# A change to a kernel

A Trainium2 kernel in Tile. Each change is traced through the code before it is run; then its result is given, and at the end why.

## The inputs

From the reference program:

~~~python
D_MODEL = 1024
BATCH = 1
SEQ = 1024
DEPTH = 1
N_MIXERS = 4
EPS = 1e-6
POOL_WINDOWS = (2, 4, 8, 16)
POOL_GROUP = D_MODEL // len(POOL_WINDOWS)
S5_GROUP = 16
S5_GROUPS = D_MODEL // S5_GROUP
S5_STATE = 64
S5_DT_MIN = 1e-3
S5_DT_MAX = 1e-1
LRU_WIDTH = D_MODEL
LRU_BLOCKS = 4
LRU_BLOCK = LRU_WIDTH // LRU_BLOCKS
LRU_CONV = 4
LRU_C = 8.0
SB_HEADS = 16
SB_HEAD_DIM = D_MODEL // SB_HEADS
SB_Q_BLOCK = 128
FFN_HIDDEN = 2816
FFN_CONV = 3
kernel_name = "interleaved_pool_s5_rglru_stickbreak_trunk"
~~~

The reference program's inputs, by name, type and shape:

~~~text
x: float32 [1, 1024, 1024]
norm_mix_g: float32 [1, 1024]
norm_ffn_g: float32 [1, 1024]
pool_w: float32 [1, 4, 256, 256]
pool_b: float32 [1, 1024]
pool_scale: float32 [1, 1024]
s5_lam_re: float32 [0, 64, 64]
s5_lam_im: float32 [0, 64, 64]
s5_log_dt: float32 [0, 64]
s5_b_re: float32 [0, 64, 64, 16]
s5_b_im: float32 [0, 64, 64, 16]
s5_c_re: float32 [0, 64, 16, 64]
s5_c_im: float32 [0, 64, 16, 64]
s5_d: float32 [0, 1024]
s5_w_out: float32 [0, 1024, 2048]
s5_b_out: float32 [0, 2048]
lru_w_in: float32 [0, 1024, 2048]
lru_conv_w: float32 [0, 4, 1024]
lru_conv_b: float32 [0, 1024]
lru_w_a: float32 [0, 4, 256, 256]
lru_b_a: float32 [0, 1024]
lru_w_x: float32 [0, 4, 256, 256]
lru_b_x: float32 [0, 1024]
lru_lam: float32 [0, 1024]
lru_w_out: float32 [0, 1024, 1024]
sb_w_qkv: float32 [0, 1024, 3072]
sb_q_g: float32 [0, 64]
sb_k_g: float32 [0, 64]
sb_w_o: float32 [0, 1024, 1024]
ffn_w_in: float32 [1, 1024, 5632]
ffn_conv_w: float32 [1, 3, 5632]
ffn_conv_b: float32 [1, 5632]
ffn_w_out: float32 [1, 2816, 1024]
~~~

## The kernel

This version passes the check below.

~~~python
from contextlib import ExitStack, nullcontext
import concourse.bass as bass
import concourse.tile as tile
from concourse import mybir
from concourse._compat import with_exitstack
F32 = mybir.dt.float32
F32R = mybir.dt.float32r
BF16 = mybir.dt.bfloat16
AF = mybir.ActivationFunctionType
ALU = mybir.AluOpType
PSUM = bass.MemoryType.PSUM
P = 128
S = 1024
D = 1024
F = 2816
NS = S // P
NK = D // P
NF = F // P
NG = 4
GRP = D // NG
WINDOWS = (2, 4, 8, 16)
HALO = 16
EPS = 1e-6
FOLD = 2 * D**0.5
CW, CB, GM = 0, 3 * 2 * NF, 4 * 2 * NF
GF = GM + NK
NPAR = GF + NK
WIDE = P + HALO
SHORT = P + HALO // 2
NSHORT = 2 * NG - 2
FAC = NG * WIDE // 2
ID = FAC + 2 * NG * HALO
BD = ID + P
NOPS_A = 3
XBUFS = 5
BY_DMA = 4
PAD = 24
NH = 512
HALVES = [slice(0, NH), slice(NH, D)]
NP2 = NF // 2
def woven(t):
    return t.rearrange("p (a b) -> p b a", a=2)
def apart(bank):
    return bank.rearrange("p (b a) -> p a b", a=2)
def halved(t, n=2):
    return t.rearrange("p (a b) -> p a b", a=n)
@with_exitstack
def trunk_kernel(ctx: ExitStack, tc: tile.TileContext, x, consts, par, rows, pool_w, w_in, w_out, out):
    nc = tc.nc
    const = ctx.enter_context(tc.tile_pool(name="const", bufs=1))
    dram = ctx.enter_context(tc.tile_pool(name="dram", bufs=1, space=bass.MemoryType.DRAM))
    ps_x = ctx.enter_context(tc.tile_pool(name="ps_x", bufs=2, space=PSUM))
    nop_a = ctx.enter_context(tc.tile_pool(name="nop_a", bufs=1))
    hls = ctx.enter_context(tc.tile_pool(name="hls", bufs=1))
    work = ctx.enter_context(tc.tile_pool(name="work", bufs=1, side="right"))
    mid = ExitStack()
    n2_pool = mid.enter_context(tc.tile_pool(name="n2_pool", bufs=1, side="right"))
    pre = ExitStack()
    pp = pre.enter_context(tc.tile_pool(name="pre", bufs=1))
    ps_p = pre.enter_context(tc.tile_pool(name="ps_p", bufs=3, space=PSUM))
    def bank2(name):
        return ps_p.tile([P, 2 * NH], F32, tag="ps", name=name)
    def raw_tile(name):
        return work.tile([P, 2, D], F32, tag="raw", name=name, bufs=2)
    def hl_tile(name):
        return hls.tile([P, 2, NH], F32R, tag="hl", name=name, bufs=7)
    def split(src, name, log=None):
        t = hl_tile(name)
        nc.scalar.activation(t[:, 0, :], src, AF.Copy)
        m = nc.vector.tensor_tensor(t[:, 1, :], src, t[:, 0, :].bitcast(F32), ALU.subtract)
        if log is not None:
            log.append(m.ins)
        return t
    xs = {}
    def load_x(j):
        if j < 2 or j >= 2 + XBUFS:
            xs[j] = hls.tile([P, D], F32, tag="hl", name=f"x{j}", bufs=7)
        else:
            xs[j] = pp.tile([P, D], F32, tag="x", name=f"x{j}", bufs=XBUFS)
        for cols in HALVES if j == 0 else [slice(0, D)]:
            nc.sync.dma_start(xs[j][:, cols], x[j * P : (j + 1) * P, cols])
    cst = pp.tile([P, BD], F32, tag="cst", name="cst")
    band = pp.tile([P, NG, WIDE], F32, tag="band", name="band")
    def affine(t, src, op, fill, base, pattern, step):
        nc.gpsimd.affine_select(out=t, in_=src, compare_op=op, fill=fill, base=base, pattern=pattern, channel_multiplier=step)
    rows_raw = raw_tile("rows_raw")
    scale = rows_raw[:, 0, :GRP]
    gain8 = rows_raw[:NK, 1, 2 * P : 3 * P]
    rows8, bias8 = (rows_raw[:NK, 1, i * NH : i * NH + 2 * P].rearrange("k (r p) -> k r p", p=P) for i in range(2))
    bias8 = bias8.bitcast(F32R)
    idle = work.tile([P, NH], BF16, tag="sum", name="idle", bufs=3)
    nc.gpsimd.memset(idle, 0.0)
    nc.vector.memset(scale, 0.0)
    eps_t = const.tile([P, 1], F32, tag="eps", name="eps_t")
    nc.vector.memset(eps_t, D * EPS)
    warm = pp.tile([P, 1], F32, tag="warm", name="warm")
    with tc.issue_after(nc.scalar.dma_start(scale[:NG, :], rows[0].rearrange("(g d) -> g d", d=GRP)).ins):
        nc.scalar.activation(warm, eps_t, AF.Sqrt)
    nc.gpsimd.dma_start(rows8, rows.rearrange("r (k p) -> k r p", p=P))
    pick = pp.tile([P, NG], F32, tag="pick", name="pick")
    nc.gpsimd.memset(pick, 0.0)
    affine(pick, pick, ALU.not_equal, 1.0, 0, [[1, NG]], -1)
    bias_hl = pp.tile([P, D], F32R, tag="bias_hl", name="bias_hl")
    nc.gpsimd.memset(bias_hl.bitcast(F32), 0.0)
    for g, w in enumerate(WINDOWS):
        m = band[:, g, :]
        nc.gpsimd.memset(m, FOLD / w)
        affine(m, m, ALU.is_ge, 0.0, 0, [[1, WIDE]], -1)
        affine(m, m, ALU.is_gt, 0.0, w, [[-1, WIDE]], 1)
        affine(m, m, ALU.not_equal, FOLD / w - FOLD, 0, [[1, WIDE]], -1)
    par_sb = const.tile([P, NPAR + PAD], F32, tag="par", name="par_sb")
    wp_raw = raw_tile("wp_raw").rearrange("p a (c d) -> p (a c) d", d=GRP)
    idle_ps = bank2("idle_ps")[:, :NH]
    def keep_warm(n):
        for _ in range(n):
            nc.tensor.matmul(idle_ps, idle[:, :P], idle, start=True, stop=True)
    keep_warm(7)
    load_x(0)
    nc.sync.dma_start(cst[:, :ID], consts[:, :ID])
    load_x(1)
    nc.sync.dma_start(par_sb[:, GM:NPAR], par[:, GM:])
    nc.sync.dma_start(cst[:, ID:], consts[:, ID:])
    for g in range(0, NG, 2):
        nc.sync.dma_start(wp_raw[:, 2 * g : 2 * g + 4, :], pool_w[g : g + 2].rearrange("g (k p) d -> p (g k) d", p=P))
    load_x(2)
    band0 = cst[:, :FAC].bitcast(BF16).rearrange("p (g s) -> p g s", s=WIDE)
    fac = cst[:, FAC:ID].rearrange("p (c t) -> p c t", t=HALO)
    ident = cst[:, ID:]
    marks = {}
    def rstd_of(src, name, halves=False):
        junk = pp.tile([P, D], BF16, tag="junk", name=f"junk_{name}")
        st = pp.tile([P, 8], F32, tag="st", name=f"st_{name}", bufs=8)
        part, first, ms, root, q, inv, half = (st[:, i : i + 1] for i in range(7))
        bias = eps_t
        if halves:
            bias = first
            nc.scalar.activation(junk[:, :NH], src[:, :NH], AF.Square, accum_out=half)
            nc.vector.tensor_scalar(first, half, D * EPS, None, op0=ALU.add)
            src, junk = src[:, NH:], junk[:, NH:]
        nc.scalar.activation(junk, src, AF.Square, accum_out=part)
        marks[name] = nc.scalar.activation(root, part, AF.Sqrt, bias=bias).ins
        nc.vector.tensor_scalar(ms, part, first if halves else D * EPS, None, op0=ALU.add)
        nc.vector.scalar_tensor_tensor(q, root, root, ms, op0=ALU.mult, op1=ALU.add)
        nc.vector.reciprocal(inv, q)
        return root, inv
    def normed(out, src, r):
        return nc.vector.tensor_scalar(out, src, r[0], r[1], op0=ALU.mult, op1=ALU.mult).ins
    bands, stats = {}, {}
    def mixer_norm(j):
        t = bands[j] = pp.tile([P, NG, WIDE], F32, tag="bandr", name=f"bandr{j}", bufs=2)
        for groups in [slice(0, 2), slice(2, 4)] if j == 0 else [slice(0, NG)]:
            marks[f"band{j}"] = normed(t[:, groups, :], (band if j else band0)[:, groups, :], stats[j])
    def slots(name):
        ps, last = bank2(name), ps_x.tile([P, NH], F32, tag="X", name=f"{name}x")
        return [
            halved(ps)[:, :, : NSHORT // 2 * SHORT].rearrange("p b (c t) -> p b c t", t=SHORT),
            last[:, : 2 * WIDE].rearrange("p (c t) -> p c t", t=WIDE),
        ]
    def parted(t, n):
        return t[:, :NSHORT, :n].rearrange("p (b c) t -> p b c t", b=2), t[:, NSHORT:, : min(2 * n, t.shape[2])]
    def windows(ps, src, weights, n):
        for c in range(NK):
            b, i = divmod(c, NSHORT // 2)
            o, cols = (ps[0][:, b, i], min(n, SHORT)) if c < NSHORT else (ps[1][:, c - NSHORT], n)
            m = nc.tensor.matmul(o[:, :cols], src[:, c * P : (c + 1) * P], weights[:, c // 2, :cols], start=True, stop=True)
        return m.ins
    ones = pp.tile([P, P], F32R, tag="ones", name="ones")
    nc.vector.memset(ones.bitcast(F32), 1.0)
    wps = pp.tile([P, 2 * NG, GRP], F32, tag="wps", name="wps")
    def scale_rows():
        ps = bank2("ps_scale")
        rows_b = [ps[:, g * GRP : (g + 1) * GRP] for g in range(NG)]
        for g in range(NG):
            marks["scale"] = nc.tensor.matmul(rows_b[g], pick[:, g : g + 1].to_broadcast([P, P]), scale, start=True, stop=True).ins
        return rows_b
    def mixer_weights(scale_b, chunks):
        for c in chunks:
            marks["wps"] = nc.vector.scalar_tensor_tensor(
                wps[:, c, :], scale_b[c // 2], par_sb[:, GM + c : GM + c + 1], wp_raw[:, c, :], op0=ALU.mult, op1=ALU.mult
            ).ins
    b8 = rows8[:, 1, :]
    bias_row = dram.tile([1, D], F32, tag="bias_row", name="bias_row")
    biased = {}
    def bias_spread():
        biased["tile"] = work.tile([P, D], F32, tag="ha", name="bias_b", bufs=1)
        nc.sync.dma_start(biased["tile"], bias_row.to_broadcast([P, D]))
    def bias_into(j):
        if j >= BY_DMA:
            biased[j] = nc.gpsimd.dma_start(xs[j], biased["tile"], accum_op=ALU.add).ins
    def pool_bias():
        marks["bias"] = nc.scalar.activation(bias8[:, 0, :], b8, AF.Copy).ins
        marks["bias_dve"] = nc.vector.tensor_tensor(bias8[:, 1, :], b8, bias8[:, 0, :].bitcast(F32), ALU.subtract).ins
        nc.gpsimd.dma_start(bias_row.rearrange("o (k p) -> (o k) p", p=P), b8)
        for l in range(2):
            m = nc.sync.dma_start(bias_hl[l : l + 1, :].bitcast(F32), bias8[:, l, :].bitcast(F32)).ins
        with tc.issue_after(m):
            for j in range(3, NS):
                load_x(j)
                if j == 4:
                    bias_spread()
            marks["loads"] = nc.sync.dma_start(par_sb[:, :GM], par[:, :GM]).ins
    def gain_rows():
        ps = ps_x.tile([P, NH], F32, tag="X", name="ps_gain")[:NK, :P]
        marks["gain_pe"] = nc.tensor.matmul(ps, par_sb[:, GF : GF + NK], ident, start=True, stop=True).ins
        marks["gain"] = nc.scalar.activation(
            gain8.rearrange("k (s a) -> k a s", a=2), ps.rearrange("k (a s) -> k a s", a=2), AF.Copy, scale=FOLD
        ).ins
        gain_row = dram.tile([1, D], F32, tag="gain_row", name="gain_row")
        nc.gpsimd.dma_start(gain_row.rearrange("o (k p) -> (o k) p", p=P), gain8)
        gain_b = pp.tile([P, D], F32, tag="gain_b", name="gain_b")
        marks["gain_load"] = nc.gpsimd.dma_start(gain_b, gain_row.to_broadcast([P, D])).ins
        return gain_b
    ds, gains = {}, []
    def mixer_window(j, ps=None):
        ps = slots(f"psd{j}") if ps is None else ps
        n = WIDE if j < NS - 1 else P
        marks[f"psd{j}"] = windows(ps, xs[j], bands.pop(j), n)
        dh = ds[j] = pp.tile([P, NK, WIDE], F32, tag="dh", name=f"dh{j}", bufs=2)
        if j == 0:
            more, op = fac, ALU.mult
        else:
            more, op = ds["halo"], ALU.add
        for o, m in zip(ps, parted(more, HALO if j == 0 else HALO // 2)):
            o = o[..., : m.shape[-1]]
            marks["first"] = nc.vector.tensor_tensor(o, o, m, op).ins
        for o, i in zip(parted(dh, min(n, SHORT)), ps):
            k = min(n, i.shape[-1])
            marks[f"dh{j}"] = nc.scalar.activation(o[..., :k], i[..., :k], AF.Copy).ins
        ds["halo"] = dh[:, :, P:]
    n2s = {}
    x1_dram = dram.tile([S, D], F32, tag="x1_dram", name="x1_dram")
    def mixer_out(j, stats=True):
        dh = ds.pop(j)
        ps = bank2(f"psy{j}")
        for c in range(NK):
            o = ps[:, c // 2 * GRP : (c // 2 + 1) * GRP]
            m = nc.tensor.matmul(
                o, dh[:, c, :P], wps[:, c, :], start=c % 4 == 0, stop=j >= BY_DMA and c % 4 == 3, skip_group_check=True
            )
        for h in range(0 if j >= BY_DMA else 2):
            cols = slice(h * NH, (h + 1) * NH)
            m = nc.tensor.matmul(ps[:, cols], ones, bias_hl[:, cols], start=False, stop=True, skip_group_check=True)
        marks[f"psy{j}"] = m.ins
        x1 = n2s[j] = xs.pop(j)
        marks[j] = nc.vector.tensor_tensor(x1, ps, x1, ALU.add).ins
        marks[f"x1_{j}"] = nc.sync.dma_start(x1_dram[j * P : (j + 1) * P, :], x1).ins
        if stats:
            mixer_out_stats(j)
    def mixer_out_stats(j):
        n2s[j] = (n2s[j], rstd_of(n2s[j], f"b{j}"))
    def ffn_norm(j):
        x1, r = n2s[j]
        n2 = n2s[j] = pp.tile([P, D], F32, tag="n2", name=f"n2_{j}", bufs=2)
        nc.vector.tensor_tensor(r[1], r[0], r[1], ALU.mult)
        marks[f"n{j}"] = nc.vector.scalar_tensor_tensor(n2, x1, r[1], gains[0], op0=ALU.mult, op1=ALU.mult).ins
    n2f = n2_pool.tile([P, NK, S], F32, tag="n2f", name="n2f")
    nops = {}
    def nop_tile(pool, name):
        return pool.tile([P, 2, 4, NH], F32R, tag="nop", name=name, bufs=NOPS_A if pool is nop_a else 7 - NOPS_A)
    for b in ("B11", "T1", "B21"):
        nops[b] = nop_tile(nop_a, b)
    def ffn_operand(j):
        n2 = n2s.pop(j)
        ps = bank2(f"pst{j}")
        for c in range(NK):
            nc.tensor.transpose(ps[:, c * P : (c + 1) * P], n2[:, c * P : (c + 1) * P], ident)
        ps3 = ps.rearrange("p (c a s) -> p c a s", c=NK, a=2)
        lo, hi = slice(0, 4), slice(4, 8)
        half, q = divmod(j, NS // 2)
        cols = slice(q * P // 2, (q + 1) * P // 2)
        here, first = (n2f[:, :, h * NH : (h + 1) * NH].rearrange("p c (a s) -> p c a s", a=2)[:, :, :, cols] for h in (half, 0))
        if half == 0:
            split_n(nops["B11"], ps3[:, lo], cols)
            split_n(nops["B21"], ps3[:, hi], cols)
            nc.scalar.activation(here, ps3, AF.Copy)
            return
        b11, b12, b22 = first[:, lo], ps3[:, lo], here[:, hi]
        nc.scalar.activation(b22, ps3[:, hi], AF.Copy)
        sub(b11, b11, b12)
        marks["T1"] = split_n(nops["T1"], b11, cols)
        sub(here[:, lo], b22, b12)
    def split_n(t, src, cols=None, ks=slice(None)):
        h, l = (t[:, i, ks] if cols is None else t[:, i].rearrange("p k (a s) -> p k a s", a=2)[:, :, :, cols] for i in range(2))
        hi = nc.scalar.activation(h, src, AF.Copy).ins
        return hi, nc.vector.tensor_tensor(l, src, h.bitcast(F32), ALU.subtract).ins
    order = [j + k * NP2 for j in range(NP2) for k in range(2)]
    raws, sums, aops = {}, {}, {}
    def load_in(n):
        raws[n] = raw_tile(f"win{n}")
        nc.sync.dma_start(raws[n], w_in[order[n]])
    def sub(out, a, b):
        nc.vector.tensor_tensor(out, a, b, ALU.subtract)
    def add(out, a, b):
        nc.vector.tensor_tensor(out, a, b, ALU.add)
    def tmp(name):
        return work.tile([P, NH], F32, tag="sum", name=name, bufs=3)
    def sums_in(n, *names):
        def more(out, a):
            nc.gpsimd.dma_start(out, a, accum_op=ALU.add)
        a11, a12, a21, a22 = (raws[n][:, i, k * NH : (k + 1) * NH] for i in range(2) for k in range(2))
        for name in names:
            if name == "load":
                s3 = sums[n, "S3"] = tmp(f"S3_{n}")
                with tc.issue_after(marks["loads" if n < 2 else f"x1_{NS - 1}"]):
                    nc.sync.dma_start(s3, w_in[order[n]][:, 0, :NH])
            elif name == "S3":
                more(sums[n, "S3"], a21)
            elif name == "S1":
                more(a21, a22)
            elif name == "S2":
                sums[n, "S2"] = a11
                more(a11, a21)
            else:
                sums[n, "S4"] = a12
                more(a12, a11)
    def prep_in(n, op):
        a11, a12, a21, a22 = (raws[n][:, i, k * NH : (k + 1) * NH] for i in range(2) for k in range(2))
        if op in ("S1", "S2") and (n, "S3") not in sums:
            s3 = sums[n, "S3"] = tmp(f"S3_{n}")
            add(s3, a11, a21)
            add(a21, a21, a22)
        if op in ("S2", "S4") and (n, "S2") not in sums:
            sums[n, "S2"] = a11
            add(a11, a21, a11)
        if op == "S4" and (n, "S4") not in sums:
            add(a12, a12, a11)
        if op == "S3":
            src = sums[n, "S3"]
        else:
            src = {"A11": a11, "A12": a12, "S1": a21, "A22": a22, "S2": a11, "S4": a12}[op]
        log = []
        aops[n, op] = split(src, f"{op}s_{n}", log)
        marks[op, n] = log[0]
        if op == "A22" and n + 2 < NF:
            load_in(n + 2)
            sums_in(n + 2, "load", "S3", "S1")
    def product(bank, a, b, opens):
        m = 0
        for k in range(4):
            ks = slice(k * P, (k + 1) * P)
            for i, l in ((0, 0), (0, 1), (1, 0)):
                nc.tensor.matmul(bank, a[:, i, ks], woven(b[:, l, k, :]), start=opens and m == 0, stop=m == 11, skip_group_check=not opens)
                m += 1
    STEPS = {
        "P1": ("A11", "B11", "X"), "P6": ("S2", "T2", "Y"), "P5": ("S1", "T1", "Z"), "P2": ("A12", "B21", "X"),
        "P7": ("S3", "T3", "Y"), "P3": ("S4", "B22", "Z"), "P4": ("A22", "T4", "Y"),
    }
    banks, hid = {}, {}
    def small(tag, name, bufs):
        return work.tile([P, NH], F32, tag=tag, name=name, bufs=bufs)
    def multiply(n, p):
        a, b, z = STEPS[p]
        opens = p in ("P1", "P6", "P5")
        if opens:
            pool = ps_x if z == "X" else ps_yz
            banks[n, z] = pool.tile([P, NH], F32, tag=z, name=f"{z}{n}")
        product(banks[n, z], aops.pop((n, a)), nops[b], opens)
    def step(n, p):
        a, b, z = STEPS[p]
        if (n, a) in aops:
            multiply(n, p)
        bank = banks[n, z]
        tt = nc.vector.tensor_tensor
        if p == "P1":
            hid[n, "q1"] = small("q1", f"q1_{n}", 2)
            nc.scalar.activation(hid[n, "q1"], bank, AF.Copy, scale=-1.0)
        elif p == "P2":
            hid[n, "a"] = work.tile([P, S], F32, tag="ha", name=f"ha{n}", bufs=1)
            nc.scalar.activation(hid[n, "a"][:, :NH], bank, AF.Copy)
        elif p == "P6":
            hid[n, "q2"] = tmp(f"q2_{n}") if n < 2 else late.tile([P, NH], F32, tag="q2", name=f"q2_{n}", bufs=2)
            marks[f"q2_{n}"] = tt(hid[n, "q2"], bank, hid[n, "q1"], ALU.subtract).ins
        elif p == "P5":
            hid[n, "r"] = left.tile([P, NH], F32, tag="r", name=f"r_{n}", bufs=2)
            tt(hid[n, "r"], hid[n, "q1"], bank, ALU.subtract)
        elif p == "P7":
            hid[n, "b"] = late.tile([P, S], F32, tag="hb", name=f"hb{n}", bufs=1)
            m = tt(hid[n, "b"][:, NH:], hid[n, "r"], bank, ALU.subtract).ins
            if n < 2:
                with tc.issue_after(m):
                    tt(hid[n, "a"][:, NH:], banks[n, "Z"], hid[n, "q2"], ALU.add)
                    for k in ((10, 11), (14,))[n]:
                        prep_event(k + LOOK)
        elif p == "P3":
            if n >= 2:
                tt(hid[n, "a"][:, NH:], bank, hid[n, "q2"], ALU.add)
        else:
            tt(hid[n, "b"][:, :NH], hid[n, "q1"], bank, ALU.subtract)
    def conv(src, f, kind):
        t = late.tile([P, S], F32, tag=kind, name=f"{kind}{f}", bufs=2)
        w = [par_sb[:, CW + 3 * f + i : CW + 3 * f + i + 1] for i in range(3)]
        nc.scalar.activation(t, src, AF.Identity, bias=par_sb[:, CB + f : CB + f + 1], scale=w[2])
        nc.vector.scalar_tensor_tensor(t[:, 1:], src[:, : S - 1], w[1], t[:, 1:], op0=ALU.mult, op1=ALU.add)
        nc.vector.scalar_tensor_tensor(t[:, 2:], src[:, : S - 2], w[0], t[:, 2:], op0=ALU.mult, op1=ALU.add)
        return t
    g_dram = [dram.tile([P, S], F32, tag=f"g{j}", name=f"g_dram{j}") for j in range(NF)]
    def gated(n):
        j = order[n]
        val = conv(hid[n, "a"], j, "val")
        gate = conv(hid[n, "b"], NF + j, "gate")
        nc.scalar.activation(gate, gate, AF.Silu)
        nc.vector.tensor_tensor(val, val, gate, ALU.mult)
        nc.sync.dma_start(g_dram[j], val)
    events = [(n, p) for p in ("P1", "P2") for n in range(2)]
    events += [(n, p) for p in ("P5", "P3") for n in range(2)] + [(n, p) for n, p in ((0, "P6"), (1, "P6"), (0, "P7"), (0, "P4"), (1, "P7"), (1, "P4"))]
    events += [(n, p) for n in range(2, NF) for p in STEPS]
    LOOK = 5
    def prep_event(k):
        if k < len(events):
            n, p = events[k]
            prep_in(n, STEPS[p][0])
    def event(k):
        if k >= 4 and k not in (9, 10, 11, 14):
            prep_event(k + LOOK)
        n, p = events[k]
        step(n, p)
        if p == "P4":
            gated(n)
    def stat(j):
        if j in xs and j not in stats:
            stats[j] = rstd_of(xs[j], f"a{j}", halves=j == 0)
    first = slots("psd0")
    scale_b = scale_rows()
    stat(0)
    mixer_norm(0)
    with tc.issue_after(marks["band0"]):
        nc.vector.tensor_tensor(b8, b8, rows8[:, 0, :], ALU.mult)
        stat(1)
    with tc.issue_after(marks["scale"]), tc.issue_after(marks["a1"]):
        mixer_window(0, first)
    with tc.issue_after(marks["first"]):
        mixer_norm(1)
    with tc.issue_after(marks["band1"]):
        mixer_weights(scale_b, range(1))
    with tc.issue_after(marks["dh0"]), tc.issue_after(marks["wps"]):
        pool_bias()
    with tc.issue_after(marks["bias_dve"]):
        mixer_weights(scale_b, range(1, 2 * NG))
    with tc.issue_after(marks["psd0"]), tc.issue_after(marks["bias"]):
        gains.append(gain_rows())
    with tc.issue_after(marks["gain"]), tc.issue_after(marks["wps"]):
        stat(2)
    with tc.issue_after(marks["gain_pe"]), tc.issue_after(marks["a2"]), tc.issue_after(marks["wps"]):
        mixer_window(1)
    with tc.issue_after(marks["first"]):
        mixer_norm(2)
    with tc.issue_after(marks["psd1"]), tc.issue_after(marks["band2"]), tc.issue_after(marks["dh1"]):
        mixer_out(0)
        stat(3)
    for j in range(2, NS + 4):
        if 2 < j < NS:
            mixer_norm(j)
        if j == 3:
            with tc.issue_after(marks["band3"]):
                ffn_norm(0)
        if 1 <= j - 1 < NS and j > 2:
            mixer_window(j - 1)
            bias_into(j - 1)
        if j == NS + 1:
            with tc.issue_after(marks[f"n{NS - 2}"]):
                prep_event(4)
        if 1 <= j - 2 < NS:
            with tc.issue_after(marks["S1", 0] if j == NS + 1 else marks[f"band{min(j, 4)}"]):
                mixer_out(j - 2)
        if 1 <= j - 2 < NS:
            ffn_norm(j - 2)
        if 0 <= j - 4 < NS:
            ffn_operand(j - 4)
        if j in (4, 6):
            load_in(j // 2 - 2)
            sums_in(j // 2 - 2, "load")
        if j == 4:
            sums_in(0, "S3")
        if j == 6:
            with tc.issue_after(biased[5]):
                sums_in(1, "S3")
                sums_in(0, "S1")
        if 6 <= j <= 8:
            with tc.issue_after(marks[j - 2]), tc.issue_after(marks[f"b{j - 3}"]):
                for k in {6: (0,), 7: (1, 2), 8: (3,)}[j]:
                    prep_event(k)
        if j == 7:
            with tc.issue_after(biased[6]):
                sums_in(0, "S2")
        if j == 8:
            with tc.issue_after(biased[7]):
                sums_in(1, "S1")
                sums_in(0, "S4")
                sums_in(1, "S2", "S4")
        if j in (8, 10, 11):
            event((8, 10, 11).index(j))
        stat(j + 1)
        stat(j + 2)
    pre.close()
    nop_b = ctx.enter_context(tc.tile_pool(name="nop_b", bufs=1))
    left = ctx.enter_context(tc.tile_pool(name="left", bufs=1))
    ps_yz = ctx.enter_context(tc.tile_pool(name="ps_yz", bufs=3, space=PSUM))
    for b in ("T2", "T3", "B22", "T4"):
        nops[b] = nop_tile(nop_b, b)
    for k in range(4, 4 + LOOK):
        if k != 4:
            with tc.issue_after(marks["T1"][1] if k == 8 else marks[NS - 1]), tc.issue_after(marks[f"b{NS - 1}"]):
                prep_event(k)
    s0, s1 = slice(0, NH), slice(NH, S)
    lo, hi = slice(0, 4), slice(4, 8)
    halves = [slice(0, 2), slice(2, 4)]
    t1, t3, b22, t4 = n2f[:, lo, s0], n2f[:, lo, s1], n2f[:, hi, s1], n2f[:, hi, s0]
    event(3)
    with tc.issue_after(marks["T1"][0]), tc.issue_after(marks["T1"][1]):
        event(4)
        for ks in halves:
            split_n(nops["B22"], b22[:, ks], ks=ks)
    event(5)
    event(6)
    for ks in halves:
        nc.vector.scalar_tensor_tensor(b22[:, ks], b22[:, ks], -1.0, t1[:, ks], op0=ALU.mult, op1=ALU.subtract)
        split_n(nops["T2"], b22[:, ks], ks=ks)
    event(7)
    prep_event(9 + LOOK)
    sums_in(2, "S2")
    event(8)
    for ks in halves:
        split_n(nops["T3"], t3[:, ks], ks=ks)
    event(9)
    for ks in halves:
        nc.vector.scalar_tensor_tensor(t4[:, ks], b22[:, ks], -1.0, t4[:, ks], op0=ALU.mult, op1=ALU.subtract)
        split_n(nops["T4"], t4[:, ks], ks=ks)
    mid.close()
    late_stack = ExitStack()
    late = late_stack.enter_context(tc.tile_pool(name="late", bufs=1, side="right"))
    event(10)
    multiply(2, "P1")
    for k in range(11, len(events)):
        event(k)
    late_stack.close()
    fin = ctx.enter_context(tc.tile_pool(name="fin", bufs=1, side="right"))
    free = []
    def take(name):
        if not free:
            take.n += 1
            if take.n <= 2:
                t = raw_tile(f"blk{take.n}").rearrange("p a (b s) -> p (a b) s", s=NH)
            elif take.n <= 9:
                pool = nop_a if take.n in (3, 5, 6) else nop_b
                t = pool.tile([P, 8, NH], F32, tag="nop", name=f"blk{take.n}", bufs=NOPS_A if pool is nop_a else 7 - NOPS_A)
            else:
                return work.tile([P, NH], F32, tag="q1", name=f"blk_{name}", bufs=2)
            free.extend(t[:, i, :] for i in range(t.shape[1]))
        return free.pop(0)
    take.n = 0
    s_half = (s0, s1)
    src = {
        "A11": lambda f: g_dram[f][:, s0], "A21": lambda f: g_dram[f][:, s1],
        "A12": lambda f: g_dram[f + NP2][:, s0], "A22": lambda f: g_dram[f + NP2][:, s1],
        "B11": lambda f: w_out[f * P : (f + 1) * P, s0], "B12": lambda f: w_out[f * P : (f + 1) * P, s1],
        "B21": lambda f: w_out[(f + NP2) * P : (f + NP2 + 1) * P, s0],
        "B22": lambda f: w_out[(f + NP2) * P : (f + NP2 + 1) * P, s1],
    }
    blk = {}
    def load_block(name, f):
        t = blk[name, f] = take(f"{name}_{f}")
        nc.sync.dma_start(t, src[name](f))
    streamed = {}
    def load_stream(name, f):
        load_stream.n += 1
        t = streamed[name, f] = fin.tile([P, NH], F32, tag="stream", name=f"{name}s_{f}", bufs=4) if load_stream.n % 3 else tmp(f"{name}s_{f}")
        nc.sync.dma_start(t, src[name](f))
    load_stream.n = 0
    def do_sum(name, f):
        a11, a21, a22, b11, b12, b22 = (blk.get((k, f)) for k in ("A11", "A21", "A22", "B11", "B12", "B22"))
        out, l, r, op = {
            "T1": (b11, b12, b11, sub), "S1": (a21, a21, a22, add), "S2": (a11, a21, a11, sub),
            "T2": (b11, b22, b11, sub), "T3": (b12, b22, b12, sub), "S3": (a21, a22, a11, sub),
        }[name]
        op(out, l, r)
    WHERE = {
        "P1": ("A11", "B11"), "P2": ("A12", "B21"), "P5": ("A21", "B11"), "P6": ("A11", "B11"),
        "P3": ("A12", "B22"), "P7": ("A21", "B12"), "P4": ("A22", "B21"),
    }
    def prep_out(p, f):
        l, r = (streamed.pop((k, f)) if k in ("A12", "B21") else blk[k, f] for k in WHERE[p])
        if p == "P3":
            sub(l, l, blk["A11", f])
        if p == "P4":
            sub(r, r, blk["B11", f])
        return split(l, f"oA{p}_{f}"), split(r, f"oB{p}_{f}", lasts)
    chains = {"P1": ("X", True), "P2": ("Y", True), "P5": ("X", True), "P6": ("Y", True), "P3": ("X", False), "P7": ("Y", False), "P4": ("X", True)}
    oevents = [(p, f) for p in chains for f in range(NP2)]
    obanks, oops, zs = {}, {}, {}
    def z_tile(name, i):
        return fin.tile([P, NH], F32, tag="z", name=f"{name}_{i}", bufs=12)
    chores, lasts, asked = [], [], {}
    def z_start(name, rows_, cols):
        def load(i):
            z = zs[name, i] = z_tile(name, i)
            r = rows_ * NH + i * P
            nc.sync.dma_start(z, x1_dram[r : r + P, s_half[cols]])
        def base(i):
            z = zs[name, i]
            add(z, z, zs["q1", i])
        chores.extend([(load, (0, 1)), (load, (2, 3))] + [(base, (i,)) for i in range(4)])
    def z_add(name, set_, rows_, cols, last, rest=None):
        banks_ = [obanks[set_, i] for i in range(4)]
        def go(i):
            parts = [(slice(0, NH // 2), banks_[i])]
            if rest is not None and i == 3:
                parts = [(slice(0, NH // 4), banks_[i][:, : NH // 2]), (slice(NH // 4, NH // 2), rest[:, : NH // 2])]
            for c, bank in parts:
                z = halved(zs[name, i])[:, :, c]
                add(z, apart(bank), z)
                if last:
                    r = rows_ * NH + i * P
                    nc.sync.dma_start(halved(out[r : r + P, s_half[cols]])[:, :, c], z)
        chores.extend((go, (i,)) for i in range(4))
    for f in range(NP2):
        load_block("A11", f)
        load_block("B11", f)
    todo = [("B12", f) for f in range(NP2)] + [(name, f) for f in range(NP2) for name in ("A21", "A22")] + [("B22", f) for f in range(NP2)]
    OLOOK, TAIL, STREAMS = 2, 3, 6
    SLOOK = OLOOK + STREAMS // 2 - 1
    NEEDS = {"P5": ("T1", "S1"), "P6": ("S2", "T2"), "P7": ("S3", "T3")}
    ahead = [(name, f) for name in ("T1", "S1", "S2", "T2", "T3", "S3") for f in range(NP2)]
    def earliest(name, f):
        place = {"T1": f, "S2": f, "T2": 2 * NP2 + f, "S3": 2 * NP2 + f}.get(name, 0) - OLOOK
        return max([place, SLOOK + 1] + [asked.get((k, f), len(oevents)) - SLOOK + 4 for k in {"T1": ("B12",), "S1": ("A21", "A22"), "T2": ("B22",), "T3": ("B22",)}.get(name, ())])
    for k in range(-SLOOK, len(oevents)):
        p, f = oevents[k + SLOOK] if k + SLOOK < len(oevents) else (None, 0)
        for _ in range({"P1": 2, "P2": 1, "P5": 1}.get(p, 0)):
            asked[todo[0]] = k + SLOOK
            load_block(*todo.pop(0))
        for name in {"P2": ("A12", "B21"), "P3": ("A12",), "P4": ("B21",)}.get(p, ()):
            load_stream(name, f)
        if k < -OLOOK:
            continue
        with tc.issue_after(lasts[-1]) if lasts else nullcontext():
            room = 4
            if k + OLOOK < len(oevents):
                e = oevents[k + OLOOK]
                for name in NEEDS.get(e[0], ()):
                    if (name, e[1]) in ahead:
                        do_sum(name, e[1])
                        ahead.remove((name, e[1]))
                        room -= 1
                oops[e] = prep_out(*e)
                room -= 2 + (e[0] in ("P3", "P4"))
            if k < 0:
                continue
            p, f = oevents[k]
            if chores and f:
                do, args = chores.pop(0)
                with tc.issue_after(lasts[-1]) if p == "P4" and f > 6 else nullcontext():
                    for i in args:
                        do(i)
                room -= 1
            while room > 0 and ahead and k >= earliest(*ahead[0]):
                do_sum(*ahead.pop(0))
                room -= 1
        set_, opens = chains[p]
        if f == 0 and opens:
            for i in range(4):
                tag = ("XXYY" if set_ == "X" else "YZZZ")[i]
                pool = ps_x if tag == "X" else ps_yz
                obanks[set_, i] = pool.tile([P, NH], F32, tag=tag, name=f"o{p}{i}")
        if k >= len(oevents) - TAIL:
            if f < NP2 - 1:
                continue
            rest = ps_yz.tile([P, NH], F32, tag="Z", name="rest")
            second = slice(NH // 2, NH)
            z = halved(zs["z21", 3])[:, :, NH // 4 :]
            add(z, apart(obanks[set_, 3][:, second]), z)
            steps = [(i, g, slice(0, NH), obanks[set_, i]) for i in range(3) for g in range(NP2 - TAIL, NP2)]
            steps += [(3, g, c, t[:, : NH // 2]) for c, t in ((slice(0, NH // 2), obanks[set_, 3]), (second, rest)) for g in range(NP2 - TAIL, NP2)]
        else:
            steps = [(i, f, slice(0, NH), obanks[set_, i]) for i in range(4)]
        for i, g, c, bank in steps:
            a, b = oops[p, g]
            alone = opens and (p, i) != ("P4", 3)
            for m, (u, v) in enumerate(((0, 0), (0, 1), (1, 0))):
                first = g == (NP2 - TAIL if c.start else 0) and m == 0
                nc.tensor.matmul(
                    bank, a[:, u, i * P : (i + 1) * P], woven(b[:, v, :])[:, c.start // 2 : c.stop // 2, :],
                    start=opens and first, stop=g == NP2 - 1 and m == 2, skip_group_check=not alone,
                )
        if f == NP2 - 1:
            if p == "P1":
                for i in range(4):
                    zs["q1", i] = z_tile("q1", i)
                    nc.scalar.activation(halved(zs["q1", i]), apart(obanks["X", i]), AF.Copy)
                z_start("z11", 0, 0)
            elif p == "P2":
                z_add("z11", "Y", 0, 0, True)
                z_start("z22", 1, 1)
            elif p == "P5":
                z_add("z22", "X", 1, 1, False)
                z_start("z12", 0, 1)
            elif p == "P6":
                z_add("z12", "Y", 0, 1, False)
            elif p == "P3":
                z_add("z12", "X", 0, 1, True)
                z_start("z21", 1, 0)
            elif p == "P7":
                z_add("z22", "Y", 1, 1, True)
                z_add("z21", "Y", 1, 0, False)
            else:
                z_add("z21", "X", 1, 0, True, rest)
                while chores:
                    do, args = chores.pop(0)
                    for i in args:
                        do(i)
def constants():
    import numpy as np
    r, t, h = np.arange(P)[:, None], np.arange(WIDE), np.arange(HALO)
    fac = [np.tile(w / np.minimum(h + 1, w), (P, 2)) for w in WINDOWS]
    inside = [(r > t - w) & (r <= t) for w in WINDOWS]
    first = [(m - np.eye(P, WIDE) * np.minimum(t + 1, w)) / w * FOLD for m, w in zip(inside, WINDOWS)]
    def packed(blocks):
        bits = np.concatenate(blocks, axis=1).astype(np.float32).view(np.uint32)
        assert not (bits & 0xFFFF).any()
        return np.ascontiguousarray((bits >> 16).astype(np.uint16)).view(np.float32)
    turn = np.eye(P).reshape(P, P // 2, 2).transpose(0, 2, 1).reshape(P, P)
    blocks = [packed(first)] + fac + [turn]
    return np.concatenate([b.astype(np.float32) for b in blocks], axis=1)
def kernel(**inputs):
    import numpy as _np
    import concourse.bacc as _bacc
    import concourse.tile as _tile
    from concourse import mybir as _mybir
    from concourse.bass_utils import run_bass_kernel_spmd as _run
    a = {k: _np.asarray(v) for k, v in inputs.items()}
    columns = lambda v, n: v.reshape(n, P).T
    conv_w = a["ffn_conv_w"][0].reshape(3, 2 * NF, P).transpose(2, 1, 0).reshape(P, 3 * 2 * NF)
    arrays = {
        "x": a["x"][0],
        "consts": constants(),
        "par": _np.concatenate(
            [conv_w, columns(a["ffn_conv_b"][0], 2 * NF), columns(a["norm_mix_g"][0], NK), columns(a["norm_ffn_g"][0], NK)], axis=1
        ),
        "rows": _np.stack([a["pool_scale"][0], a["pool_b"][0]]),
        "pool_w": a["pool_w"][0],
        "w_in": a["ffn_w_in"][0].reshape(NK, P, 2, NF, P).transpose(3, 1, 2, 0, 4).reshape(NF, P, 2, D),
        "w_out": a["ffn_w_out"][0],
    }
    arrays = {f"in_{k}_dram": _np.ascontiguousarray(v) for k, v in arrays.items()}
    nc = _bacc.Bacc("TRN2", target_bir_lowering=False, num_devices=1)
    args = [
        nc.dram_tensor(k, v.shape, _mybir.dt.from_np(v.dtype), kind="ExternalInput").ap() for k, v in arrays.items()
    ]
    args.append(nc.dram_tensor("out_0_dram", (S, D), F32, kind="ExternalOutput").ap())
    with _tile.TileContext(nc) as tc:
        trunk_kernel(tc, *args)
    r = _run(nc, [arrays], core_ids=[0])
    return r.results[0]["out_0_dram"].reshape(1, S, D)
~~~

## The check

Each version is built for the chip and then run in the instruction-level simulator with its race detector on. The run must end, and the outputs must be finite and agree with the reference within bounds. A version can fail by a data race, a semaphore race, a deadlock, NaN or inf, wrong values, a read of memory that it has not written, or a refusal by the build. The simulator fills memory that was never written with NaN and refuses most reads of bytes that still belong to an earlier tile. Tile gives a tile its slot at its first write; tiles of one tag take their slots in the order in which the code first writes them, while other ready work may be reordered; a deadlock over slots is found when the kernel is built. The race detector takes semaphore waits and drains, with what follows from them, as order. Queue order serves between TensorE's matmuls and transposes, except in the row-tile case below; on another engine it does not order a compute instruction's write after an earlier compute instruction's read, whatever the distance. It also counts as data races, when nothing orders them, two engines on one PSUM bank and 32-partition quadrant, reads included; two matmuls from different row tiles of one tiling mode into one bank and quadrant; and two Pool instructions in which different Q7 cores both read or both write the same 16 partitions, the cores being counted from each operand's start partition. A wait on an engine's compute instruction covers its earlier compute instructions. Most reads of SBUF or PSUM bytes last written under another tensor's name are refused, padding included.

## Change 1, to the kernel above

~~~diff
--- before.py
+++ after.py
@@ -377,7 +377,7 @@
             hid[n, "b"] = late.tile([P, S], F32, tag="hb", name=f"hb{n}", bufs=1)
             m = tt(hid[n, "b"][:, NH:], hid[n, "r"], bank, ALU.subtract).ins
             if n < 2:
-                with tc.issue_after(m):
+                with tc.issue_after(m), tc.issue_after(marks["q2_1"]):
                     tt(hid[n, "a"][:, NH:], banks[n, "Z"], hid[n, "q2"], ALU.add)
                     for k in ((10, 11), (14,))[n]:
                         prep_event(k + LOOK)
@@ -517,7 +517,6 @@
         split_n(nops["T2"], b22[:, ks], ks=ks)
     event(7)
     prep_event(9 + LOOK)
-    sums_in(2, "S2")
     event(8)
     for ks in halves:
         split_n(nops["T3"], t3[:, ks], ks=ks)
~~~

### Trace

1. The diff, hunk by hunk.
- Hunk 1: in `step`, branch `P7` with `n < 2`, adds `tc.issue_after(marks["q2_1"])` around the `hid[n, "a"]` add and the `prep_event` calls. It touches VectorE queue order, `work` tag "sum" (bufs=3) and `hls` tag "hl" (bufs=7).
- Hunk 2: removes `sums_in(2, "S2")`, the accumulating GpSimd DMA `more(a11, a21)` on `raws[2]`, and the entry `sums[2, "S2"]`.

2. Does `marks["q2_1"]` exist when read? Events 0-3 are P1, P1, P2, P2; 4-7 are P5, P5, P3, P3; 8=(0,P6), 9=(1,P6), 10=(0,P7), 11=(0,P4), 12=(1,P7), 13=(1,P4). `event(9)` sets ``marks[f"q2_{n}"]`` for n=1, and `event(10)` follows it in the code. The key is present.

3. Can the new edge close a cycle? It adds edges from `q2_1` to the VectorE instructions of the block, all traced later.
- `q2_1` needs bank (1,Y), `q1_1` and a "sum" slot.
- The "sum" tiles in order are idle, S3_0, S3_1, q2_0, S3_2, q2_1. `S3_2` is made in `event(8)` through `prep_event(13 - ...)`: k=8 calls `prep_event(13)`=(1,P4), and k=6 calls `prep_event(11)`=(0,P4), op A22, so `S3_2` comes from `event(6)` and `S3_3` from `event(8)`. The order is therefore idle, S3_0, S3_1, S3_2, S3_3, q2_0, q2_1.
- `S3_2` takes idle's slot. `S3_3` takes S3_0's, freed by the split in `prep_event(10)`, called from `event(5)`. `q2_0` takes S3_1's, freed by `prep_event(12)` in `event(7)`.
- `q2_1` needs a fourth release among S3_2, S3_3 and q2_0.

4. Which release serves `q2_1`? For n=2 the events are 14=P1, 15=P6 (S2), 16=P5, 17=P2, 18=P7 (S3), 19=P3, 20=P4.
- `S3_2` is read in `prep_event(18)`, called from `event(13)`.
- `S3_3` is read in `prep_event(25)`, called from `event(20)`.
- `q2_0` is read only by `tt(hid[n, "a"][:, NH:], banks[n, "Z"], hid[n, "q2"], ALU.add)`. For n<2 that line runs in the P7 block, since P3 has `if n >= 2`.
In the passing code this add does not wait on `q2_1`, so `q2_0` is released there and `q2_1` gets the slot. After the change that add is queued behind `q2_1`, so `q2_0` cannot be the one freed.

5. Can `S3_2` be freed instead, before `q2_1`? Its split calls `hl_tile`, and tiles of tag "hl" are first written in code order. The splits traced before it are: prep 14 (before `event(8)`), preps 15 and 16 (inside the block of `event(10)`, k=10,11), prep 17 (`event(12)`), prep 19 (inside the block of `event(12)`, k=14), then prep 18.
- The first write of each "hl" tile is the ScalarE copy `nc.scalar.activation(t[:, 0, :], src, AF.Copy)`, which gets no edge from a VectorE `issue_after`.
- With `sums[2, "S2"]` gone, `prep_in(2, "S2")` runs `add(a11, a21, a11)` on VectorE inside the block, so it is now behind `q2_1`.
- The split's ScalarE copy reads `a11` after that add, so the first write of `S2s_2` waits on `q2_1`.
- `S3s_2` is a later "hl" tile, so its first write follows that of `S2s_2`. `S3_2` cannot be released before `q2_1`, and `S3_3` is read later still.

6. The cycle: `q2_1` waits for a "sum" slot. `q2_0` waits on the edge to `q2_1`. `S3_2` and `S3_3` wait on "hl" first writes behind `S2s_2`, which waits on the add, which waits on `q2_1`. All three slots are held by tiles whose release needs `q2_1`.

7. Check that the three are really live together. `S3_2` and `S3_3` precede `q2_0` and `q2_1` in first-write order through `nc.sync.dma_start(s3, ...)`, so both hold slots before `q2_1` asks. `bufs=3` in `tmp` leaves no spare.

8. Values after hunk 2. The removed DMA forms a11+a21 after `more(a21, a22)`. The fallback `add(a11, a21, a11)` forms the same sum, with `(2, "S3")` already in `sums` from "load". `A11s_2` (prep 14) reads `a11` before the add, and Tile tracks that dependency. Both operands are SBUF tiles starting at partition 0, legal for VectorE. The arithmetic is unchanged.

9. Weighing. Hunk 2 alone is numerically neutral. Hunk 1 removes the release that gave `q2_1` its slot, and step 5 shows the two other holders are blocked on every schedule. The forecast is a deadlock over the "sum" slots, found when the kernel is built, before any simulation.

Verdict before the run: it deadlocks (chance of passing: 6 in 100).

### Result

The version deadlocked.

~~~text
DeadlockException: Deadlock detected!
Tile blk3_3814 (needed by I-3816, InstDMACopy from kernel.py::561) is waiting for a slot of tag 'nop' of pool 'nop_a' (bufs=3); all of that tag's slots are held by B11_152, B21_154, T1_153.
Tile ha1_817 (needed by I-818, InstActivation from kernel.py::369) is waiting for a slot of tag 'ha' of pool 'work' (bufs=1); all of that tag's slots are held by ha0_776.
Tile win4_1070 (needed by I-1071, InstDMACopy from kernel.py::290) is waiting for a slot of tag 'raw' of pool 'work' (bufs=2); all of that tag's slots are held by win2_862, win3_907.
Tile blk4_3823 (needed by I-3825, InstDMACopy from kernel.py::561) is waiting for a slot of tag 'nop' of pool 'nop_b' (bufs=4); all of that tag's slots are held by B22_791, T2_789, T3_790, T4_792.
Tile q2_1_945 (needed by I-946, InstTensorTensor from kernel.py::372) is waiting for a slot of tag 'sum' of pool 'work' (bufs=3); all of that tag's slots are held by S3_2_864, S3_3_909, q2_0_926.
If the tiles on a line above must be live at the same time, raise bufs= for their tag or give some of them another tag.
  line 748, in kernel: with _tile.TileContext(nc) as tc:
~~~

## Trying a fix

Steps 4 to 6 hold: `q2_1_945` waits on 'sum' (bufs=3), held by `S3_2_864`, `S3_3_909` and `q2_0_926`. The new `issue_after` also catches the add that frees `q2_0`. This repair frees that add, keeping the edge on the preparations and the removal of `sums_in(2, "S2")`.

~~~diff
--- before.py
+++ after.py
@@ -378,8 +378,9 @@
             m = tt(hid[n, "b"][:, NH:], hid[n, "r"], bank, ALU.subtract).ins
             if n < 2:
-                with tc.issue_after(m), tc.issue_after(marks["q2_1"]):
+                with tc.issue_after(m):
                     tt(hid[n, "a"][:, NH:], banks[n, "Z"], hid[n, "q2"], ALU.add)
-                    for k in ((10, 11), (14,))[n]:
-                        prep_event(k + LOOK)
+                    with tc.issue_after(marks["q2_1"]):
+                        for k in ((10, 11), (14,))[n]:
+                            prep_event(k + LOOK)
         elif p == "P3":
             if n >= 2:
~~~

The add for n=0 again waits only for its data and `m`, so `q2_0` frees its slot for `q2_1`. Preps 15 and 16 wait behind `q2_1`, whose needs are all traced before them, among them "hl" tiles up to prep 9 for its product, prep 10 for `m`, and prep 12 for the slot of `q2_0`. No tile or byte is added. The fallback `add(a11, a21, a11)` forms the same sum. The remaining risk is another slot cycle through "hl" or "ha", which looks small. Chance of passing: 89 in 100.

The patched version passed the check.

The run confirms that the version builds and passes in the simulator; it was not run on a chip. The patch cures the fault. It gives up one part of the change: the n = 0 add is no longer queued behind `q2_1`. For n = 1 the kept edge adds nothing, since `m` already follows `q2_1` through bank Y. No run tested either hunk alone.

## Why change 1 failed

The rule comes from the message and the code: a tile waits until a slot of its tag is free, and a slot is freed only after its tile's last use. An edge may not put every holder's last use behind the waiting write. In the original kernel the `hid[0, "a"]` add followed only `m` and its data, so the slot of `q2_0` came free. With three slots the changed order cannot be met.

On a chip. The build stops while the instructions are being ordered, so no program exists and nothing reaches a chip.

The trace in hindsight. Step 4 decided it: the one reader of `q2_0` moved behind `q2_1`. Step 6 named the holders that the message prints.

Step 3 opened with two false statements and corrected them itself. "idle, S3_0, S3_1, q2_0, S3_2, q2_1" is really idle, S3_0, S3_1, S3_2, S3_3, q2_0, q2_1. "`S3_2` is made in `event(8)`" is really `event(6)`, through `prep_event(11)`.

Step 5 leaves prep 13 out of its list of splits; `event(8)` makes it between preps 14 and 15. Its sentence on the first write of each "hl" tile is true of the tiles from `split` only: `x0`, `x1` and `x7` have that tag too and are first written by the DMA in `load_x`. It blocks `S3_2` through the removed `sums_in(2, "S2")` and missed that `add(a12, a12, a11)` in prep 19 is also behind `q2_1`. The first hunk alone therefore likely deadlocks too (not run). The patched version bears out step 8's values in the simulator.

To carry over. When an `issue_after` edge puts instructions behind the first write of a tile, list the holders of that tile's tag at that point. Check that at least one holder's last use is not behind the new edge, whether directly, through data or through the first-write order of another tag.
